# A change to a kernel

A Trainium2 kernel in Tile. Each change is traced through the code before it is run; then its result is given, and at the end why.

## The inputs

From the reference program:

~~~python
D_MODEL = 1024
BATCH = 1
SEQ = 512
DEPTH = 1
F32 = jnp.float32
CHUNK = 64
N_BRANCH = 4
BRANCH_WIDTH = D_MODEL
EPS = 1e-6
SSM_HEAD_DIM = 64
SSM_HEADS = BRANCH_WIDTH // SSM_HEAD_DIM
SSM_GROUPS = 4
SSM_STATE = 128
SSM_CONV = 4
SSM_XBC = BRANCH_WIDTH + 2 * SSM_GROUPS * SSM_STATE
LRU_BLOCKS = 16
LRU_BLOCK = BRANCH_WIDTH // LRU_BLOCKS
LRU_CONV = 4
LRU_C = 8.0
RET_HEADS = 8
RET_QK_DIM = 64
RET_V_DIM = BRANCH_WIDTH // RET_HEADS
RET_QK = RET_HEADS * RET_QK_DIM
ROPE_BASE = 10000.0
RWKV_HEAD = 64
RWKV_HEADS = BRANCH_WIDTH // RWKV_HEAD
RWKV_W_LORA = 64
RWKV_A_LORA = 64
RWKV_G_LORA = 128
RWKV_IN = 3 * BRANCH_WIDTH + RWKV_W_LORA + RWKV_A_LORA + RWKV_G_LORA
RWKV_LN_EPS = 64e-5
D_FF = 256 * ((8 * D_MODEL // 3 + 255) // 256)
FFN_CONV = 3
IN_SPLITS = (BRANCH_WIDTH, SSM_XBC, SSM_HEADS,
             BRANCH_WIDTH, BRANCH_WIDTH,
             RET_QK, RET_QK, BRANCH_WIDTH, BRANCH_WIDTH,
             RWKV_IN,
             N_BRANCH * D_MODEL)
def setup_inputs(seed=0):
    out = dict(first_inputs(seed))
    for name, value in second_inputs(seed + 1).items():
        if name != "x":
            out[name + "_2"] = value
    return out
def setup_inputs(seed=0):
    import zlib
    import numpy as np
    out = dict(_drawn_inputs(seed))
    spreads = {}
    factors = {'mix_norm_2': 8.0,
     'w_in_2': 5.684,
     'a_cmp_pos_k_2': 8.0,
     'a_cmp_w1_k_2': 8.0,
     'a_cmp_w2_k_2': 8.0,
     'a_cmp_pos_v_2': 8.0,
     'a_cmp_w1_v_2': 8.0,
     'a_cmp_w2_v_2': 8.0,
     'b_sinks_2': 64.0,
     'c_q_norm_2': 8.0,
     'c_w_q_up_2': 8.0,
     'c_kv_norm_2': 8.0,
     'c_w_kv_up_2': 8.0,
     'w_branch_gate_2': 8.0,
     'w_branch_a_2': 7.421,
     'w_branch_b_2': 8.0,
     'w_branch_c_2': 8.0,
     'w_out_2': 5.061,
     'ffn_norm_2': 52.82,
     'ple_norm_2': 64.0,
     'w_ple_gate_2': 39.464,
     'p_2': 8.0,
     'w_ple_proj_2': 8.0}
    for name, (base, spread) in spreads.items():
        noise = np.random.default_rng([zlib.crc32(name.encode()), seed]).standard_normal(out[name].shape)
        drawn = base * np.exp(spread * noise) if base else spread * noise
        out[name] = __import__('jax').numpy.asarray(drawn.astype(out[name].dtype))
    for name, factor in factors.items():
        out[name] = (out[name] * factor).astype(out[name].dtype)
    return out
~~~

## The kernel

This version passes the check below. Parts that the changes do not touch are left out, as marked.

~~~python
import math
from contextlib import ExitStack
import concourse.bass as bass
import concourse.tile as tile
from concourse import mybir
from concourse.masks import make_identity
from concourse._compat import with_exitstack
F32 = mybir.dt.float32
F32R = mybir.dt.float32r
I32 = mybir.dt.int32
AF = mybir.ActivationFunctionType
ALU = mybir.AluOpType
AX = mybir.AxisListType
PSUM = bass.MemoryType.PSUM
DRAM = bass.MemoryType.DRAM
P = 128
S = 512
D = 1024
KC = D // P
EPS = 1e-6
# ... lines 21 to 27 stand in the diff
def _param_layout():
    sizes = [
        ("norm_mix", 8), ("ssm_conv_w", 64), ("ssm_conv_b", 16), ("ssm_norm", 8), ("ssm_d", 8),
        ("lru_conv_w", 32), ("lru_conv_b", 8), ("lru_b_a", 8), ("lru_b_i", 8), ("lru_lam", 8),
        ("ret_norm", 8), ("rwkv_mu", 26), ("rwkv_w0", 8), ("rwkv_a0", 8), ("rwkv_k_k", 8),
        ("rwkv_k_a", 8), ("rwkv_r_k", 8), ("rwkv_ln_w", 8), ("rwkv_ln_b", 8), ("norm_ffn", 8),
        ("ffn_conv_w", 132), ("ffn_conv_b", 44), ("norm_final", 8),
        ("mix_norm_2", 16), ("ffn_norm_2", 16), ("ple_norm_2", 16), ("c_q_norm_2", 4),
        ("c_kv_norm_2", 4), ("final_norm_2", 8),
    ]
    out, c = {}, 0
    for n, w in sizes:
        out[n] = (c, w)
        c += w
    return out, c
PAR, NPAR = _param_layout()
CON = {}
_c = 0
for _n, _w in (("bdones", 128), ("maskb", 128), ("maskk", 128), ("causal", 128), ("scanm", 512),
               ("cos", 512), ("sin", 512)):
    CON[_n] = (_c, _w)
    _c += _w
NCON = _c
CON2 = {}
_c = 0
for _n, _w in (("cneg", 128), ("bneg", 256), ("cm01", 128), ("cmneg", 128), ("freq", 4)):
    CON2[_n] = (_c, _w)
    _c += _w
NCON2 = _c
class Unit:
    def __init__(self, b, pool, T, n, sc, keys, mask, mw, v, out, gate=None, sink=None, add=False, done=None):
        self.__dict__.update(locals())
    def scores(self):
        b, n = self.b, self.n
        pt = b.psum()
        for lo, hi, prods in self.keys:
            for i, (q, k) in enumerate(prods):
                b.mm(pt[:, lo * n:hi * n], q, k, start=i == 0, stop=i == len(prods) - 1)
        self.s = pt[:, :self.T * n].rearrange("p (t n) -> p t n", t=self.T)
    def softmax(self):
        b, n, T, s, nc = self.b, self.n, self.T, self.s, self.b.nc
        d = s[:, :, n - self.mw:]
        b.add(d, d, b.con2[self.mask][:, None].to_broadcast([P, T, self.mw]))
        mx, sm = b.t2("a2", T), b.t2("a2", T)
        nc.vector.tensor_reduce(mx, s, axis=AX.X, op=ALU.max)
        if self.sink is None:
            b.ts(mx, mx, -self.sc)
        else:
            b.ts(mx, mx, self.sc)
            b.tt(mx, mx, self.sink, ALU.max)
            es = b.t2("a2", T)
            b.sub(es, self.sink, mx)
            b.ts(mx, mx, -1.0)
            b.act(es, es, AF.Exp)
        self.P = b.pt_(self.pool, "P")
        for t in range(T):
            b.act(self.P[:, t * n:(t + 1) * n], s[:, t], AF.Exp, bias=mx[:, t:t + 1], scale=self.sc,
                  accum=sm[:, t:t + 1])
        if self.sink is not None:
            b.add(sm, sm, es)
        nc.vector.reciprocal(sm, sm)
        if self.gate is not None:
            b.mul(sm, sm, self.gate)
        self.coef = sm
    def transposes(self):
        b, w = self.b, self.T * self.n
        pt = b.psum()
        for k in range(w // P):
            b.nc.tensor.transpose(pt[:, k * P:(k + 1) * P], self.P[:, k * P:(k + 1) * P], b.ident)
        self.PT = b.pt_(self.pool, "PT")
        b.act(self.PT[:, :w], pt[:, :w], AF.Copy)
    def values(self):
        b, T = self.b, self.T
        po = b.plt()
        nb = self.n // P
        for t in range(T):
            for k in range(nb):
                b.mm(po[:, 64 * t:64 * t + 64], self.PT[:, (t * nb + k) * P:(t * nb + k + 1) * P], self.v[t][k],
                     start=k == 0, stop=k == nb - 1)
        if self.add:
# ... lines 108 to 114 left out
class B:
    def __init__(self, ctx, tc, ap):
# ... lines 117 to 119 left out
        self.wr = e(tc.tile_pool(name="wr", bufs=NWR))
        self.wh = e(tc.tile_pool(name="wh", bufs=3))
        self.tiny = e(tc.tile_pool(name="tiny", bufs=4))
        self.hp = e(tc.tile_pool(name="hp", bufs=1))
        self.pj = e(tc.tile_pool(name="pj", bufs=2, space=PSUM))
        self.ps = e(tc.tile_pool(name="ps", bufs=4, space=PSUM))
        self.pl = e(tc.tile_pool(name="pl", bufs=2, space=PSUM))
        self.dr = e(tc.tile_pool(name="dr", bufs=1, space=DRAM))
        self.n = 0
    def name(self, s):
        self.n += 1
        return f"{s}{self.n}"
# ... lines 132 to 137 left out
    def mm(self, out, lhsT, rhs, start=True, stop=True):
# ... lines 139 to 159 left out
        return self.pj.tile([P, S], F32, tag="pj", name=self.name("pj"))
# ... lines 161 to 170 left out
        raw = self.wr.tile([P, 1024], F32, tag="wr", name=self.name("wr"))
        self.dma(raw[:, :n], src)
        hi = self.wh.tile([P, 1024], F32R, tag="whi", name=self.name("whi"))
        lo = self.wh.tile([P, 1024], F32R, tag="wlo", name=self.name("wlo"), bufs=2)
# ... lines 175 to 177 left out
        (wh, wl), (xh, xl) = ws, xs
        self.mm(out, wh, xh, start=first, stop=False)
        self.mm(out, wh, xl, start=False, stop=False)
        self.mm(out, wl, xh, start=False, stop=last)
# ... lines 182 to 188 left out
    def proj(self, src, x, kc=KC, m=P):
        return self.pmm(self.wtile(src, kc * m), 0, x, kc, m)
# ... lines 191 to 259 left out
    def new_h(self):
        self.h = tuple([self.hp.tile([P, S], F32R, tag=t, name=self.name(t), bufs=KC) for _ in range(KC)]
                       for t in ("hhi", "hlo"))
    def first_norm(self):
        self.new_h()
        with self.tc.tile_pool(name="n1", bufs=1) as pool:
            xt = pool.tile([P, KC, S], F32, name="xt0")
            acc = pool.tile([P, S], F32, name="xacc")
            row = pool.tile([P, S], F32, name="xrow")
            for c in range(KC):
                self.dma(xt[:, c], self.ap["xT"][c])
            for c in range(KC):
# ... lines 272 to 278 left out
            for c in range(KC):
# ... lines 280 to 283 left out
    def rwkv_setup(self, pool):
# ... lines 285 to 302 left out
        for i in range(2):
# ... lines 304 to 309 left out
            self.bd.append(t)
# ... lines 311 to 315 left out
    def rwkv_lora(self, pool):
        t = self.mix(pool, self.proj(self.w1(0), self.h), 24, "mr", 2)
        self.act(self.twl[:64], t[:64], AF.Tanh)
        self.act(self.tal[64:], t[64:], AF.Copy)
        t = self.mix(pool, self.proj(self.w1(1), self.h), 25, "mr", 2)
        self.act(self.sg, t, AF.Tanh, scale=0.5)
        self.ts(self.sg, self.sg, 0.5, 0.5, ALU.mult, ALU.add)
    def rwkv_proj(self, pool, p):
        out = []
        for i, tag in enumerate(("mr", "mk", "mv")):
            ps = self.proj(self.w1(2 + 3 * p + i), self.h)
            out.append(self.mix(pool, ps, 8 * i + p, tag, 2))
# ... lines 328 to 451 left out
    def rwkv_scan_setup(self, pool):
        self.zb = []
        for i in range(2):
# ... lines 455 to 458 left out
            self.zb.append(t)
# ... lines 460 to 510 left out
    def rwkv_out(self, pool, p, o, y):
# ... lines 512 to 534 left out
        pg = self.psum()
        self.mm(pg, self.g2[:, p * P:(p + 1) * P], self.sg)
        self.mul(t, t, pg)
        self.dma(y[p], t)
    def conv4(self, pool, ps, w, n, ch, b, tag, bufs=2, taps=4):
# ... lines 540 to 545 left out
    def lru(self, pool, c, y):
        nc = self.nc
        e = lambda tag, bufs=1: pool.tile([P, S], F32, tag=tag, name=self.name(tag), bufs=bufs)
        ps = self.proj(self.w1(26 + 2 * c + 1), self.h)
# ... lines 550 to 573 left out
        pg = self.proj(self.w1(26 + 2 * c), self.h)
        g = e("lg")
        self.act(g, pg, AF.Square, scale=math.sqrt(0.044715))
        self.stt(g, g, 1.0, pg, ALU.add, ALU.mult)
        self.act(g, g, AF.Tanh, scale=GC)
        self.stt(g, g, 1.0, pg, ALU.add, ALU.mult)
# ... lines 580 to 583 left out
    def silu_gate(self, pool, ps, tag, tmp, bufs=1):
# ... lines 585 to 590 left out
    def ssm_setup(self, pool, tmp):
        nc, dr = self.nc, self.dr
        pt = self.proj(self.ap["w_dt"], self.h, m=16)
# ... lines 594 to 657 left out
    def ssm_conv(self, pool, i, ch, tag, bufs):
        ps = self.proj(self.w1(i), self.h)
# ... lines 660 to 665 left out
    def ssm_group(self, pool, g, y):
# ... lines 667 to 685 left out
        xs.append(self.ssm_conv(pool, base + 3, 2 * g + 1, "sx", 2))
# ... lines 687 to 708 left out
        for j in range(2):
# ... lines 710 to 731 left out
            z = self.silu_gate(pool, self.proj(self.w1(base + 4 + j), self.h), "sz", ("stmp", 2))
# ... lines 733 to 741 left out
    def rope(self, pool, ps, cos, sin, half, rows, tag, bufs=1, tmp=(("ropr", 1), ("rops", 1))):
# ... lines 743 to 755 left out
    def stack(self, pool, src, e, tag, bufs=1):
# ... lines 757 to 761 left out
    def dup(self, pool, src, e, tag, bufs=1):
# ... lines 763 to 770 left out
    def ret_pair(self, pool, j, y):
# ... lines 772 to 774 left out
        q = self.rope(pool, self.proj(self.w1(base), self.h), self.con["cos"], self.con["sin"], 32, P, "rq")
        yield
        k = self.rope(pool, self.proj(self.w1(base + 1), self.h), self.con["cos"], self.con["sin"], 32, P, "rk")
# ... lines 778 to 781 left out
        for b in range(4):
            o = pv[b // 2][:, (b % 2) * 256:(b % 2) * 256 + 256]
            for kc in range(KC):
                wh, wl = wv[kc // 4]
                ws = slice((kc % 4) * 256, (kc % 4 + 1) * 256)
                self.mm3(o, (self.h[0][kc][:, blk(b)], self.h[1][kc][:, blk(b)]), (wh[:, ws], wl[:, ws]),
                         kc == 0, kc == KC - 1)
# ... lines 789 to 792 left out
        for e in range(2):
# ... lines 794 to 829 left out
            g = self.silu_gate(pool, self.proj(self.w1(base + 2 + e), self.h), "rg", ("rops", 1))
# ... lines 831 to 833 left out
    def new_y(self, pool):
        return tuple([pool.tile([P, S], F32R, tag=t, name=self.name(t), bufs=KC) for _ in range(KC)]
                     for t in ("yh", "yl"))
    def branch(self, pool, m, y, norm=None):
        yh, yl = self.new_y(pool)
        for c in range(KC):
# ... lines 840 to 846 left out
        for j in range(KC):
            pg = self.proj(self.ap["w_gate"][m * KC + j], self.h)
            th = pool.tile([P, S], F32, tag="gth", name=self.name("gth"), bufs=2)
            self.act(th, pg, AF.Tanh, scale=0.5)
            pb = self.proj(self.ap["w_branch"][m * KC + j], (yh, yl))
# ... lines 852 to 869 left out
    def spill(self):
        return self.dr.tile([KC, P, S], F32, name=self.name("xs"))
    def out_proj(self, pool, w, m, xres, gain, g0, tag="xr", bufs=4):
# ... lines 873 to 875 left out
        for j in range(KC):
            po = self.proj(w[j], m)
# ... lines 878 to 884 left out
    def ffn(self, up, down, conv, pool, done):
        groups = ((0, 8), (8, 16), (16, 22))
        t2 = lambda tag, bufs=2: pool.tile([P, S], F32, tag=tag, name=self.name(tag), bufs=bufs)
        xa = [pool.tile([P, S], F32, tag="xa", name=self.name("xa"), bufs=KC) for _ in range(KC)]
        fw, fb = PAR["ffn_conv_w"][0], PAR["ffn_conv_b"][0]
        def ups(q):
            lo, hi = groups[q]
            g = tuple([pool.tile([P, S], F32R, tag=t, name=self.name(t), bufs=16) for _ in range(lo, hi)]
                      for t in ("gh", "gl"))
            for c in range(lo, hi):
                pv = self.proj(up[2 * c], self.h)
# ... lines 896 to 899 left out
                pg = self.proj(up[2 * c + 1], self.h)
                z = t2("fg")
                self.mul(z, pg, self.row)
# ... lines 903 to 913 left out
        def downs(q, g):
            lo, hi = groups[q]
            for j in range(KC):
                pt = self.proj(down[j][:, lo * P:hi * P], g, kc=hi - lo)
# ... lines 918 to 928 left out
    def mid_norm(self, pool, xa, acc):
# ... lines 930 to 934 left out
        for c in range(KC):
# ... lines 936 to 939 left out
    def block1(self, dbg=None):
        tc = self.tc
        ys = [self.dr.tile([KC, P, S], F32, name=f"y{m}") for m in range(4)]
        self.first_norm()
        def drain(g):
            for _ in g:
                pass
        def chain(gs):
            for g in gs:
                yield from g
        def weave(main, fill, ratio):
            n, live = 0.0, True
            for _ in main:
                n += 1.0 / ratio
                while live and n >= 1.0:
                    live = next(fill, self) is not self
                    n -= 1.0
            return fill
        with tc.tile_pool(name="r1", bufs=1) as pool, tc.tile_pool(name="lr", bufs=1) as lp:
# ... lines 959 to 961 left out
            for p in range(8):
# ... lines 963 to 965 left out
                drain(self.rwkv_core(pool, p, *cur))
                drain(self.lru(lp, p, ys[1]))
        with tc.tile_pool(name="sm", bufs=1) as sp, ExitStack() as st:
# ... lines 969 to 971 left out
            rp = st.enter_context(tc.tile_pool(name="rt", bufs=1))
            fill = chain([f for g in range(4) for f in (self.ssm_group(sp, g, ys[0]), self.ret_pair(rp, g, ys[2]))])
            inv = self.rwkv_inverse(ip)
            drain(weave(inv, fill, 1.2))
            drain(fill)
            ssrow = self.cp1.tile([P, S], F32, name="ssrow")
            self.rstd_rows(self.ssacc, ssrow)
        with tc.tile_pool(name="bp", bufs=1) as bp:
            self.xp = bp
            self.merged = [self.xp.tile([P, S], F32, tag="x", name=self.name("mg"), bufs=KC) for _ in range(KC)]
            with tc.tile_pool(name="r2", bufs=1) as pool:
                self.rwkv_scan_setup(pool)
                fill = chain([self.branch(bp, 0, ys[0], ("ssm_norm", ssrow)), self.branch(bp, 1, ys[1]),
                              self.branch(bp, 2, ys[2])])
                def scans():
                    for pp in range(4):
# ... lines 988 to 990 left out
                        os = [pool.tile([P, 8, 64], F32, tag="o", name=self.name("o"), bufs=2) for _ in prs]
# ... lines 992 to 1003 left out
                drain(weave(scans(), fill, 1.0))
                drain(fill)
            drain(self.branch(bp, 3, ys[3]))
            mh, ml = self.new_y(bp)
            for c in range(KC):
                self.split(mh[c], ml[c], self.merged[c], scale=0.5)
            self.out_proj(bp, self.ap["w_out"], (mh, ml), self.ap["xT"], "norm_ffn", 0)
        with tc.tile_pool(name="ff", bufs=1) as pool:
            acc = pool.tile([P, S], F32, name="acc1")
            xa = []
            def done(j, x):
                self.norm_in(pool, j, x, None, acc)
                xa.append(x)
# ... lines 1017 to 1037 left out
    def rope_tables(self, tmp):
# ... lines 1039 to 1047 left out
        for _ in range(3):
            q = 2.0 ** (math.floor(math.log2(rest)) - 9)
            parts.append(math.floor(rest / q) * q)
            rest -= parts[-1]
        parts.append(rest)
# ... lines 1053 to 1076 left out
    def rope_load(self, pool, n, row):
        out = []
        for d in self.rope_t[n]:
# ... lines 1080 to 1083 left out
            out.append(t)
# ... lines 1085 to 1128 left out
            w = self.wr.tile([P, 1024], F32, tag="wr", name=self.name("wr"))
# ... lines 1130 to 1145 left out
    def attn_a_setup(self, pool, i):
# ... lines 1147 to 1149 left out
        pj = lambda c: self.proj(wi(c), self.h)
# ... lines 1151 to 1179 left out
        for g in range(2):
            kd.append([pool.tile([P, 2, S], F32R, tag="kd", name=self.name("kd"), bufs=4) for _ in range(2)])
# ... lines 1182 to 1188 left out
        for t in range(2):
            a["v"].append(self.to_tokens(pool, self.row_evac(pool, pj(4 + t)), "vN", bufs=4))
            yield
        ms = self.row_evac(pool, self.proj(self.ap["w_misc"][i], self.h, m=64), "ms", 1, rows=64)
# ... lines 1193 to 1199 left out
        for c in range(4):
            a["q"].append(self.rope2(pool, pj(6 + c), self.csr, 32, "qr", 4))
# ... lines 1202 to 1209 left out
    def units(self, seq):
        seq = iter(seq)
        q = []
        while True:
            u = next(seq, None)
# ... lines 1215 to 1219 left out
            q.append(u)
# ... lines 1221 to 1223 left out
            if len(q) > 3:
                w = q.pop(0)
# ... lines 1226 to 1230 left out
    def new_on(self, pool):
        return [pool.tile([P, S], F32, tag="oN", name=self.name("oN"), bufs=4) for _ in range(4)]
    def o_chunk(self, oN, o, c):
        pt = self.psum()
        for j in range(4):
            self.nc.tensor.transpose(pt[:, j * P:(j + 1) * P], oN[j][:, c * P:(c + 1) * P], self.ident)
        self.split(o[0][c], o[1][c], pt)
    def attn_a(self, pool, o):
# ... lines 1239 to 1241 left out
        oN = self.new_on(pool)
        for j in range(4):
# ... lines 1244 to 1267 left out
            self.act(oN[j], po, AF.Copy)
            yield
        def seq():
            for c in range(4):
                for e in range(2):
                    h, g = 2 * c + e, c // 2
                    q = self.stack(pool, a["q"][c], e, "qs", 2)
                    for j in range(4):
                        n = P * (j + 1)
                        for ts in (((0, 1),) if j < 2 else ((0,), (1,))):
# ... lines 1278 to 1280 left out
                            yield Unit(self, pool, len(ts), n, sc, [(0, len(ts), keys)], "cneg", P,
                                       [[a["v"][t][:, b, 64 * g:64 * g + 64] for b in range(j + 1)] for t in ts],
                                       oN[j][:, 64 * h:64 * h + 64], gate=a["g"][:, j, 3 * h + 1 + ts[0]:3 * h + 2 + ts[-1]],
                                       add=True, done=(lambda c=c: self.o_chunk(oN, o, c)) if last else None)
        yield from self.units(seq())
    def attn_b_setup(self, pool, i):
        w = self.ap["w_in2"]
        pj = lambda c: self.proj(w[i * 20 + c], self.h)
        b = {}
        k = self.rope2(pool, pj(10), self.csr, 32)
        b["kd"] = [[pool.tile([P, S], F32R, tag="bk", name=self.name("bk"), bufs=4) for _ in range(2)]
                   for g in range(2)]
        for g in range(2):
            self.dup_into(*b["kd"][g], k, g)
        yield
        b["v"] = self.to_tokens(pool, self.row_evac(pool, pj(11)), "vN", bufs=4)
        yield
        b["q"] = []
        for c in range(4):
            b["q"].append(self.dr.tile([P, S], F32, name=self.name("dq")))
            self.dma(b["q"][c], self.rope2(pool, pj(12 + c), self.csr, 32))
            yield
        self.Bb = b
    def attn_b(self, pool, i, o):
# ... lines 1305 to 1307 left out
        oN = self.new_on(pool)
        def seq():
            for c in range(4):
# ... lines 1311 to 1314 left out
                for j in range(4):
# ... lines 1316 to 1319 left out
                    yield Unit(self, pool, 2, n, sc, keys, "bneg" if j else "cneg", n, [v, v],
                               oN[j][:, c * P:(c + 1) * P],
                               sink=self.sink[:, 8 * i + 2 * c:8 * i + 2 * c + 2],
                               done=(lambda c=c: self.o_chunk(oN, o, c)) if j == 3 else None)
        yield from self.units(seq())
    def attn_c_setup(self, pool, i):
        w = self.ap["w_in2"]
        pj = lambda c: self.proj(w[i * 20 + c], self.h)
        c_ = {}
        kp, sw = self.A["kpe"], pool.tile([P, S], F32, tag="rb", name=self.name("rb"), bufs=2)
        for a in range(2):
            self.dma(sw[32 + 16 * a:48 + 16 * a], kp[48 - 16 * a:64 - 16 * a])
        cos, sin = self.csr32 = self.rope_load(pool, "32", None)
        r = slice(32, 64)
        self.mul(kp[r], kp[r], cos[r])
        self.mul(sw[r], sw[r], sin[r])
        self.add(kp[r], kp[r], sw[r])
        c_["kpe"] = kp
        for n, c0, gn in (("q", 16, "c_q_norm_2"), ("k", 18, "c_kv_norm_2")):
            xs, sq = [], []
            for u in range(2):
                x = self.row_evac(pool, pj(c0 + u))
                sq.append(pool.tile([P, S], F32, tag="rb", name=self.name("rb"), bufs=2))
                self.act(sq[u], x, AF.Square)
                xs.append(x)
                yield
            row = self.w2(pool)
            self.rstd_rows(sq, row, 256)
            hi, lo = [], []
            for u in range(2):
                self.stt(xs[u], xs[u], self.par(gn, 2 * i + u), row)
                hi.append(pool.tile([P, S], F32R, tag="c%sh" % n, name=self.name("ch"), bufs=2))
                lo.append(pool.tile([P, S], F32R, tag="c%sl" % n, name=self.name("cl"), bufs=2))
                self.split(hi[u], lo[u], xs[u])
            c_[n] = (hi, lo)
            yield
        c_["pe"] = []
        for c in range(2):
            c_["pe"].append(self.dr.tile([P, S], F32, name=self.name("dpe")))
            self.dma(c_["pe"][c], self.rope2(pool, self.proj(self.ap["w_qup"][6 * i + 3 * c + 2], c_["q"], 2),
                                             self.csr32, 16))
            yield
        self.C = c_
    def attn_c(self, pool, i, o):
        nc, a = self.nc, self.C
        sc = 96 ** -0.5
        blk = lambda b: slice(b * P, (b + 1) * P)
        wv = self.wtile(self.ap["w_kvv"][i])
        vN = [pool.tile([P, S], F32, tag="vN", name=self.name("cvN"), bufs=4) for _ in range(4)]
        for b in range(4):
            pt = self.psum()
            for u in range(2):
                s = slice(u * S, (u + 1) * S)
                self.mm3(pt, (a["k"][0][u][:, blk(b)], a["k"][1][u][:, blk(b)]), (wv[0][:, s], wv[1][:, s]),
                         u == 0, u == 1)
            self.act(vN[b], pt, AF.Copy)
        kf = []
        for e in range(2):
            t = [pool.tile([P, S], F32R, tag="bk", name=self.name("kf"), bufs=4) for _ in range(2)]
            self.act(t[0][64:96], a["kpe"][32:64], AF.Copy)
            self.tt(t[1][64:96], a["kpe"][32:64], t[0][64:96].bitcast(F32), ALU.subtract)
            kf.append(t)
        yield
        oN = self.new_on(pool)
        def seq():
            for c in range(4):
                if c % 2 == 0:
                    pe = pool.tile([P, S], F32, tag="qs", name=self.name("pe"), bufs=2)
                    self.dma(pe, a["pe"][c // 2])
                qn = self.proj(self.ap["w_qup"][6 * i + 3 * (c // 2) + c % 2], a["q"], 2)
                kn = self.proj(self.ap["w_kvk"][4 * i + c], a["k"], 2)
                for e in range(2):
                    h = 2 * c + e
                    q = slice(64 * e, 64 * e + 64)
                    r = slice(32 * (h % 4), 32 * (h % 4) + 32)
                    qf = [pool.tile([P, S], F32R, tag="qr", name=self.name("qf"), bufs=4) for _ in range(2)]
                    self.act(qf[0][:64], qn[q], AF.Copy)
                    self.tt(qf[1][:64], qn[q], qf[0][:64].bitcast(F32), ALU.subtract)
                    self.act(qf[0][64:96], pe[r], AF.Copy)
                    self.tt(qf[1][64:96], pe[r], qf[0][64:96].bitcast(F32), ALU.subtract)
                    k = kf[e]
                    self.act(k[0][:64], kn[q], AF.Copy)
                    self.tt(k[1][:64], kn[q], k[0][:64].bitcast(F32), ALU.subtract)
                    for j in range(4):
                        n = P * (j + 1)
                        keys = [(qf[x][:96, blk(j)], k[y][:96, :n]) for x, y in ((0, 0), (0, 1), (1, 0))]
                        yield Unit(self, pool, 1, n, sc, [(0, 1, keys)], "cneg", P,
                                   [[vN[b][:, 64 * h:64 * h + 64] for b in range(j + 1)]],
                                   oN[j][:, 64 * h:64 * h + 64],
                                   done=(lambda c=c: self.o_chunk(oN, o, c)) if e == 1 and j == 3 else None)
        yield from self.units(seq())
    def new_o(self, pool):
        return tuple([pool.tile([P, S], F32R, tag="o", name=self.name("o"), bufs=8) for _ in range(4)]
                     for _ in range(2))
# ... lines 1414 to 1420 stand in the diff
            yield
    def branch2(self, pool, i, m, o, gs):
        for j in range(KC):
            t = gs[j]
            pb = self.proj(self.ap["w_br2"][(i * 3 + m) * KC + j], o, 4)
            if m == 0:
                self.stt(self.merged[j], t, 1.0, pb, ALU.add, ALU.mult)
            else:
                self.stt(t, t, 1.0, pb, ALU.add, ALU.mult)
                self.add(self.merged[j], self.merged[j], t)
            yield
    def block2(self):
        tc = self.tc
        with tc.tile_pool(name="cp2", bufs=1) as self.cp2:
            self.block2_consts()
            for i in range(2):
                self.layer2(i, i == 1)
    def weave(self, main, fill, ratio):
        n, live = 0.0, True
        for _ in main:
            n += 1.0 / ratio
            while live and n >= 1.0:
                live = next(fill, self) is not self
                n -= 1.0
    def layer2(self, i, last):
        tc = self.tc
        drain, chain = _drain, _chain
        with tc.tile_pool(name="at", bufs=1) as pool:
            drain(self.attn_a_setup(pool, i))
            oa = self.new_o(pool)
            gs = [[], [], []]
            fill = chain([self.attn_b_setup(pool, i), self.attn_c_setup(pool, i), self.gates2(pool, i, 0, gs[0])])
            self.weave(self.attn_a(pool, oa), fill, 2.0)
            drain(fill)
            mg = [pool.tile([P, 2, S], F32, tag="kd", name=self.name("mg"), bufs=4) for _ in range(4)]
            self.merged = [mg[j // 2][:, j % 2] for j in range(KC)]
            ob = self.new_o(pool)
            fill = chain([self.branch2(pool, i, 0, oa, gs[0]), self.gates2(pool, i, 1, gs[1])])
            self.weave(self.attn_b(pool, i, ob), fill, 1.0)
            drain(fill)
            oc = self.new_o(pool)
            fill = chain([self.branch2(pool, i, 1, ob, gs[1]), self.gates2(pool, i, 2, gs[2])])
            self.weave(self.attn_c(pool, i, oc), fill, 2.2)
# ... lines 1464 to 1470 stand in the diff
        with tc.tile_pool(name="ff2", bufs=1) as pool:
            acc = pool.tile([P, S], F32, name=self.name("acc2_"))
            xa = []
            def done(j, x):
                if j == 0:
                    self.new_h()
                self.norm_in(pool, j, x, self.par("ple_norm_2", 8 * i + j), acc)
                xa.append(x)
            self.ffn(self.ap["ffn_up2"][44 * i:44 * i + 44], self.ap["ffn_down2"][8 * i:8 * i + 8], False, pool, done)
            self.new_row(acc)
            pt = pool.tile([P, 2, S], F32, name=self.name("pT"))
            self.dma(pt, self.ap["pT"][i])
            ph = [pool.tile([P, S], F32R, tag="gh", name=self.name("ph"), bufs=16) for _ in range(2)]
            pl = [pool.tile([P, S], F32R, tag="gl", name=self.name("pl"), bufs=16) for _ in range(2)]
            for u in range(2):
                self.split(ph[u], pl[u], pt[:, u])
            acc3 = pool.tile([P, S], F32, name=self.name("acc3_"))
            h = self.h
            if not last:
                self.x = self.spill()
                self.new_h()
            for j in range(KC):
                pg = self.proj(self.ap["w_pg"][KC * i + j], h)
                t = pool.tile([P, S], F32, tag="fg", name=self.name("fg"), bufs=2)
                self.mul(t, pg, self.row)
                self.act(t, t, AF.Tanh, scale=0.5)
                pp = self.proj(self.ap["w_pp"][KC * i + j], (ph, pl), 2)
                self.stt(t, t, 1.0, pp, ALU.add, ALU.mult)
                self.stt(xa[j], t, 0.5, xa[j], ALU.mult, ALU.add)
                if last:
                    self.norm_in(pool, j, xa[j], None, acc3)
                else:
                    self.dma(self.x[j], xa[j])
                    self.norm_in(pool, j, xa[j], self.par("mix_norm_2", 8 * (i + 1) + j), acc3)
            if not last:
                self.new_row(acc3)
            else:
                row = pool.tile([P, S], F32, name="frow")
                self.rstd_rows(acc3, row)
                for j in range(KC):
                    self.stt(xa[j], xa[j], self.par("final_norm_2", j), row)
                    self.dma(self.ap["out"][j], xa[j])
def _drain(g):
    for _ in g:
        pass
def _chain(gs):
    for g in gs:
        yield from g
@with_exitstack
def tile_two_blocks(ctx: ExitStack, tc: tile.TileContext, ap):
    b = B(ctx, tc, ap)
    b.consts()
    with tc.tile_pool(name="rp0", bufs=1) as tmp:
        b.rope_tables(tmp)
    with tc.tile_pool(name="cp1", bufs=1) as b.cp1:
        b.block1_consts()
        b.block1()
    b.block2()
def _np_consts(np):
    f = np.float32
    con = np.zeros((P, NCON), f)
    def put(name, a):
        c, w = CON[name]
        con[:, c:c + w] = a
    i = np.arange(P)
    put("bdones", (i[:, None] // 64 == i[None, :] // 64))
    s, t = i[:, None] % 64, np.arange(64)[None, :]
    put("maskb", np.concatenate([s < t, -1.0 * (s <= t)], 1))
    put("maskk", np.concatenate([s < t, 1.0 * (s <= t)], 1))
    put("causal", i[:, None] <= i[None, :])
    put("scanm", np.broadcast_to((np.arange(S) % 64 != 0), (P, S)))
    inv = f(10000.0) ** (-np.arange(0, 64, 2, dtype=f) / f(64))
    ang = np.arange(S, dtype=f)[:, None] * inv[None, :]
    put("cos", np.cos(ang).T[i % 32])
    put("sin", np.sin(ang).T[i % 32] * np.where(i % 64 < 32, -1.0, 1.0)[:, None])
    lg = np.log1p(-np.exp2(-5.0 - np.arange(8.0)))
    sp, lf = np.arange(P)[:, None], np.arange(S)[None, :]
    dec = np.exp(lg[:, None, None] * np.abs(lf - sp)) * (lf // 64 >= sp // 64) * 64 ** -0.5
    c2 = np.zeros((P, NCON2), f)
    def put2(name, a):
# ... lines 1551 to 1572 left out
def _arrays(np, i):
# ... lines 1574 to 1583 left out
    a["xT"] = np.ascontiguousarray(np.asarray(i["x"])[0].T).reshape(KC, P, S)
# ... lines 1585 to 1634 left out
    for l in range(2):
        k2, v2 = (v["a_cmp_w2_" + t][l].reshape(2, P, 64) for t in "kv")
        w2.append(np.concatenate([k2[0], k2[0], k2[1], k2[1], v2[0], v2[1]], 1))
    a["cmp_w2"] = np.stack(w2)
    qu = []
    for l in range(2):
        for q in range(2):
# ... lines 1642 to 1644 left out
            qu.append(_pack(np, v["c_w_q_up"][l], np.concatenate([nope, pe])))
# ... lines 1646 to 1649 left out
    a["w_bg"] = cat(lambda l: _pack(np, v["w_branch_gate"][l]))
# ... lines 1651 to 1660 left out
def kernel(**inputs):
    import numpy as np
    import concourse.bacc as bacc
    from concourse.bass_utils import run_bass_kernel_spmd
# ... lines 1665 to 1668 left out
    ap["out"] = nc.dram_tensor("out", (KC, P, S), F32, kind="ExternalOutput").ap()
# ... lines 1670 to 1674 left out
~~~

## The check

Each version is built for the chip and then run in the instruction-level simulator with its race detector on. The run must end, and the outputs must be finite and agree with the reference within bounds. A version can fail by a data race, a semaphore race, a deadlock, NaN or inf, wrong values, a read of memory that it has not written, or a refusal by the build. The simulator fills memory that was never written with NaN and refuses most reads of bytes that still belong to an earlier tile. Tile gives a tile its slot at its first write; tiles of one tag take their slots in the order in which the code first writes them, while other ready work may be reordered; a deadlock over slots is found when the kernel is built.

## Change 1, to the kernel above

~~~diff
--- before.py
+++ after.py
@@ -21,7 +21,8 @@
 FF1 = 2816
 NFF = FF1 // P
 NW2 = 3
-NWR = 2
+NWR = 3
+NG = 6
 NP = {"P": 3, "PT": 2}
 CDEC = 0.5 * math.exp(-0.5)
 GC = math.sqrt(2.0 / math.pi)
@@ -1414,7 +1415,7 @@
     def gates2(self, pool, i, m, gs):
         for j in range(KC):
             pg = self.proj(self.ap["w_bg"][i * 24 + m * 8 + j], self.h)
-            t = pool.tile([P, S], F32, tag="gt", name=self.name("gt"), bufs=KC)
+            t = pool.tile([P, S], F32, tag="gt", name=self.name("gt"), bufs=NG)
             self.mul(t, pg, self.row)
             self.act(t, t, AF.Tanh, scale=0.5)
             gs.append(t)
@@ -1464,7 +1465,8 @@
             drain(fill)
             drain(self.branch2(pool, i, 2, oc, gs[2]))
             mm = ([pool.tile([P, S], F32R, tag="o", name=self.name("mm"), bufs=8) for _ in range(KC)],
-                  [pool.tile([P, S], F32R, tag="gt", name=self.name("mm"), bufs=KC) for _ in range(KC)])
+                  [pool.tile([P, S], F32R, tag="gt" if c < NG else "oN", name=self.name("mm"),
+                             bufs=NG if c < NG else 4) for c in range(KC)])
             for c in range(KC):
                 self.split(mm[0][c], mm[1][c], self.merged[c], scale=0.5)
             self.out_proj(pool, self.ap["w_out2"][8 * i:8 * i + 8], mm, self.x, "ffn_norm_2", 8 * i, "vN", 4)
~~~

### Trace

1. Hunk 1: `NWR = 2` becomes 3, so pool `wr` (tag `wr`, [P,1024] F32) gets a third 4 KiB slot per partition; `NG = 6` is new. Hunk 2: in `gates2`, tag `gt` ([P,S] F32, 2 KiB) falls from 8 slots to 6. Hunk 3: the low half `mm[1]` takes tag `gt` for c = 0..5 and tag `oN` (4 slots) for c = 6, 7.

2. `wr`: does a third slot change any dependency? Raw weights go `self.dma(raw[:, :n], src)`, then to `hi` and `lo`, with `wh` still at 3 and `wlo` at 2. An added rotation slot only loosens a wait. Space: 4 KiB more for the whole kernel, while `at` gives back 2 × 2 KiB. Phases such as `r1`, `bp` and `ff` give nothing back, and their totals cannot be formed from the printed lines. This stays a small open risk.

3. `mm[1]`: are slots free for it? `drain(self.branch2(pool, i, 2, oc, gs[2]))` precedes it, so the readers of `gs[2]` are all written earlier. For `oN`, attention C's four tiles are last read by `o_chunk`, also written earlier. F32R and F32 tiles here are both 2 KiB, with shape [P,S]. Eight `mm[1]` tiles take 6 + 2 slots, and `split` writes each before `out_proj` reads it. The choice of tag by c adds no circular wait.

4. `gates2`, m = 0, run by hand. Each trip is `pg = self.proj(...)`, then `self.mul(t, pg, self.row)`, which is the first write of t, then an in-place tanh, then `gs.append(t)`. Trips j = 0..5 fill all six `gt` slots. Trip 6 needs a seventh, so its `mul` waits until some earlier `gt` tile is released.

5. Who releases `gs[0][0]`? Its only later reader is `branch2`, m = 0, j = 0: `self.stt(self.merged[j], t, 1.0, pb, ALU.add, ALU.mult)`. In `layer2` the gates are in the first `fill`, and `drain(fill)` runs it out before the second chain, holding `branch2(pool, i, 0, oa, gs[0])`, is made. All eight gates are therefore written in code order before any `branch2` trip. Is that alone fatal? Not necessarily: Tile can reorder other ready work, so the `branch2` trip could run while mul 6 waits, provided its own resources do not depend on mul 6.

6. What does the `branch2` trip need? `pb = self.proj(self.ap["w_br2"][...], o, 4)`. The PSUM pools are `pj` with 2 bufs, `ps` with 4 and `pl` with 2, eight banks in all, which is the whole PSUM by the Trainium skill's PSUM page. The printed accumulator line is `return self.pj.tile([P, S], F32, tag="pj", ...)`. The body of `pmm` is left out; `proj` calls it, the pool's name fits, and `psum()` is a separate helper used for scores and transposes. On that reading each `proj` takes one of two `pj` slots.

7. Slots of `pj` around the boundary: pg5 is read by mul 5 and released. pg6 and pg7 take the two slots, because tiles of one tag are first written in code order. Only mul 6 and mul 7 read them, and both wait for `gt`. pb0 comes after them in tag order and finds no slot. The cycle: mul 6 waits for gt 0's release; that waits for the stt on pb0; pb0 waits for pg6 or pg7 to be released; those wait for mul 6 or mul 7.

8. Can the attention weave break it? Attention A's units and the first `attn_b` units use `ps` and `pl`; they neither read `gs` nor release `pg6`. Any `pj` user written after pg7 would queue behind it as well. With eight `gt` slots, every mul could proceed and the two `pj` banks drained, so the old count agrees with the old code.

9. The next pair repeats the shape: `gates2(…, 1, gs[1])` writes eight tiles ahead of `branch2(…, 1, …)`.

10. Ranking: the cycle through `gt` and `pj` is independent of schedule if `proj` uses `pj`, and begins in the first second-block layer. Space growth from `NWR` is only possible. No unordered access, unwritten read or value change was found in the rest. The forecast is a slot deadlock, found when the kernel is built.

Verdict before the run: it deadlocks (chance of passing: 7 in 100).

### Result

The version deadlocked.

~~~text
DeadlockException: Deadlock detected!
Tile gt3232_15960 (needed by I-15961, InstTensorTensor from kernel.py::142) is waiting for a slot of tag 'gt' of pool 'at' (bufs=6); all of that tag's slots are held by gt3115_15451, gt3135_15539, gt3154_15621, gt3174_15709, gt3193_15790, gt3212_15872.
Tile whi3375_16468 (needed by I-16470, InstActivation from kernel.py::135) is waiting for a slot of tag 'whi' of pool 'wh' (bufs=3); all of that tag's slots are held by whi3343_16332, whi3352_16372, whi3363_16417.
Tile wlo3364_16418 (needed by I-16420, InstTensorTensor from kernel.py::142) is waiting for a slot of tag 'wlo' of pool 'wh' (bufs=2); all of that tag's slots are held by wlo3344_16333, wlo3353_16373.
Tile wr3401_16580 (needed by I-16581, InstDMACopy from kernel.py::138) is waiting for a slot of tag 'wr' of pool 'wr' (bufs=3); all of that tag's slots are held by wr3362_16415, wr3374_16466, wr3389_16527.
Tile pj3345_16336 (needed by I-16337, InstMatmult from kernel.py::140) is waiting for a slot of tag 'pj' of pool 'pj' (bufs=2); all of that tag's slots are held by pj3231_15935, pj3251_16023.
Tile o3322_16290 (needed by I-16636, InstActivation from kernel.py::135) is waiting for a slot of tag 'o' of pool 'at' (bufs=8); all of that tag's slots are held by o2784_14123, o2785_14124, o2786_14125, o2787_14126, o2788_14127, o2789_14128, o2790_14129, o2791_14130.
If the tiles on a line above must be live at the same time, raise bufs= for their tag or give some of them another tag.
  line 1672, in kernel: with tile.TileContext(nc) as tc:
~~~

## Trying a fix

Step 7 of the trace found it: `gt3232_15960` waits while six `gt` tiles fill `bufs=6`, and `pj3345_16336` waits behind `pj3231_15935` and `pj3251_16023`. The repair is to write the last two gates after the `branch2` reads that free their slots, for every m.

~~~diff
--- before.py
+++ after.py
@@ -1413,6 +1413,6 @@
         return tuple([pool.tile([P, S], F32R, tag="o", name=self.name("o"), bufs=8) for _ in range(4)]
                      for _ in range(2))
-    def gates2(self, pool, i, m, gs):
-        for j in range(KC):
+    def gates2(self, pool, i, m, gs, lo=0, hi=NG):
+        for j in range(lo, hi):
             pg = self.proj(self.ap["w_bg"][i * 24 + m * 8 + j], self.h)
             t = pool.tile([P, S], F32, tag="gt", name=self.name("gt"), bufs=NG)
@@ -1430,4 +1430,6 @@
                 self.stt(t, t, 1.0, pb, ALU.add, ALU.mult)
                 self.add(self.merged[j], self.merged[j], t)
+            if j + NG < KC:
+                _drain(self.gates2(pool, i, m, gs, j + NG, j + NG + 1))
             yield
     def block2(self):
~~~

Gates 0 to 5 fill the six slots. Gates 6 and 7 are written in `branch2` trips 0 and 1, after the last reads of gates 0 and 1, so neither waits on a later `pb`. `self.h` and `self.row` should be unchanged until `out_proj`. `branch2` keeps eight woven steps. The remaining risks are the 4 KiB that `wr` adds to phases whose totals are not printed, and a slot cycle in the changed weave. Chance of passing: 82 in 100.

The patched version passed the check.

The pass confirms that writing the last two gates inside `branch2` trips 0 and 1 closes the cycle for all three m, and that the third `wr` slot fits; the patched version was not run on a chip. The patch cures the fault for the check. It keeps `NWR = 3` and `NG = 6`, and gives up issuing gates 6 and 7 ahead of `branch2`. That `self.h` and `self.row` stay unchanged rested partly on left-out lines.

## Why change 1 failed

The message lists the waiting tiles and the holders of their slots. A tile waiting for a slot of its tag needs a holder released, and no reordering helps when that release depends on the waiting tile. A generator may be written ahead of its reader by more tiles than the tag has slots only where the reader can still run while the next write waits. Here it could not: `pb0` needed a `pj` slot, and both were held by `pg6` and `pg7`, whose `mul`s waited for `gt`. Before the change, `bufs=KC` gave all eight gates a slot, so each `mul` could run and free its `pj` tile.

On a chip. The build stops while the instructions are being ordered, so no program exists and nothing reaches a chip.

The trace in hindsight. Steps 4, 5 and 7 decided it, and they hold. Step 6 rested on left-out lines (the body of `pmm`); the message bears out its reading by showing an `InstMatmult` that waits for a `pj` tile with `bufs=2`. Step 2's doubt over the third `wr` slot is settled: the patched version keeps `NWR = 3` and passes. It also keeps the `gt`/`oN` split of `mm[1]`, which step 3 closed. Step 9 named the same shape for m = 1; the patched version does not have it, because `gates2` writes six gates ahead and `branch2` writes the other two. No run isolated that pair in the failing version.

To carry over. When a tag's `bufs` falls below the number of tiles a generator writes before their reader is issued in code order, check whether the blocked writers hold slots of a second tag, here `pj`, that the reader needs to release the first, or whether the reader depends on them in another way.
